# A change to a kernel

A Trainium2 kernel in raw Bass. Each change is traced through the code before it is run; then its result is given, and at the end why.

## The inputs

From the reference program:

~~~python
D_MODEL = 1024
BATCH = 1
SEQ = 256
DEPTH = 2
MIX = D_MODEL
A_WIDTH = MIX // 2
M_WIDTH = MIX - A_WIDTH
A_HEADS = 4
A_DH = A_WIDTH // (2 * A_HEADS)
A_DV = 2 * A_DH
M_HEADS = 4
M_DH = M_WIDTH // M_HEADS
CONV_K = 4
CHUNK = 64
Q_BLOCK = 128
N_BUCKETS = 32
MAX_DIST = 128
D_FF = (7 * D_MODEL) // 2
N_EXPERTS = 8
TOP_K = 2
EPS = 1e-6
IN_SIZES = (A_WIDTH, A_WIDTH, A_WIDTH, M_WIDTH, M_WIDTH, M_WIDTH, M_WIDTH, M_HEADS, M_HEADS)
IN_W = sum(IN_SIZES)
IN_SPLITS = tuple(int(s) for s in np.cumsum(IN_SIZES)[:-1])
kernel_name = "hymba_diffattn_mlstm_moe_trunk"
F32 = jnp.float32
_drawn_inputs = setup_inputs
def setup_inputs(seed: int = 0) -> dict:
    key = jax.random.key(seed)
    ks = jax.random.split(key, 24)
    n_dense = (DEPTH + 1) // 2
    n_moe = DEPTH // 2
    D = D_MODEL
    nrm = jax.random.normal
    gate_b = jnp.stack([
        0.1 * nrm(ks[8], (DEPTH, M_HEADS), F32),
        jnp.linspace(3.0, 6.0, M_HEADS, dtype=F32)[None, :] + 0.1 * nrm(ks[9], (DEPTH, M_HEADS), F32),
    ], axis=1)
    return {
        "x": nrm(ks[0], (BATCH, SEQ, D), F32),
        "c": nrm(ks[1], (BATCH, D), F32),
        "rel_bias": 0.5 * nrm(ks[2], (N_BUCKETS, A_HEADS), F32),
        "ada_w": 0.5 * D ** -0.5 * nrm(ks[3], (DEPTH, D, 6 * D), F32),
        "ada_b": 0.02 * nrm(ks[4], (DEPTH, 6 * D), F32),
        "norm_g": 1.0 + 0.05 * nrm(ks[5], (DEPTH, 4, D), F32),
        "w_in": D ** -0.5 * nrm(ks[6], (DEPTH, D, IN_W), F32),
        "gate_b": gate_b,
        "conv_w": CONV_K ** -0.5 * nrm(ks[10], (DEPTH, CONV_K, 2 * M_WIDTH), F32),
        "conv_b": 0.02 * nrm(ks[11], (DEPTH, 2 * M_WIDTH), F32),
        "lam_vec": 0.1 * nrm(ks[12], (DEPTH, 4, A_DH), F32),
        "attn_norm_g": 1.0 + 0.05 * nrm(ks[13], (DEPTH, A_DV), F32),
        "mlstm_norm_g": 1.0 + 0.05 * nrm(ks[14], (DEPTH, M_WIDTH), F32),
        "w_out": MIX ** -0.5 * nrm(ks[15], (DEPTH, MIX, D), F32),
        "ffn_w1": D ** -0.5 * nrm(ks[16], (n_dense, D, D_FF), F32),
        "ffn_w3": D ** -0.5 * nrm(ks[17], (n_dense, D, D_FF), F32),
        "ffn_w2": D_FF ** -0.5 * nrm(ks[18], (n_dense, D_FF, D), F32),
        "router_w": D ** -0.5 * nrm(ks[19], (n_moe, D, N_EXPERTS), F32),
        "moe_w1": D ** -0.5 * nrm(ks[20], (n_moe, N_EXPERTS, D, D_FF), F32),
        "moe_w3": D ** -0.5 * nrm(ks[21], (n_moe, N_EXPERTS, D, D_FF), F32),
        "moe_w2": D_FF ** -0.5 * nrm(ks[22], (n_moe, N_EXPERTS, D_FF, D), F32),
    }
def setup_inputs(seed=0):
    import zlib
    import numpy as np
    out = dict(_drawn_inputs(seed))
    spreads = {}
    factors = {'conv_b': 5.485}
    for name, (base, spread) in spreads.items():
        noise = np.random.default_rng([zlib.crc32(name.encode()), seed]).standard_normal(out[name].shape)
        drawn = base * np.exp(spread * noise) if base else spread * noise
        out[name] = jnp.asarray(drawn.astype(out[name].dtype))
    for name, factor in factors.items():
        out[name] = (out[name] * factor).astype(out[name].dtype)
    return out
~~~

## The kernel

This version passes the check below. Parts that the changes do not touch are left out, as marked.

~~~python
import math
from contextlib import ExitStack
import numpy as np
import concourse.bass as bass
from concourse import mybir
F32 = mybir.dt.float32
F32R = mybir.dt.float32r
I32 = mybir.dt.int32
U32 = mybir.dt.uint32
ACT = mybir.ActivationFunctionType
ALU = mybir.AluOpType
AX = mybir.AxisListType.X
P = 128
S = 256
NT = S // P
D = 1024
KT = D // P
L = 2
H = 4
DH = 64
DFF = 3584
NE = 8
NC = 512
NCH = DFF // NC
N_BUCKETS, MAX_DIST = 32, 128
EPS = 1e-6
NEG = -1e30
RAW = 14
MOE_RAW = 21
SPLIT = 4
QW = 1024
GROUPS = [("gate", 0), ("up", 0)]
# ... lines 33 to 40 left out
W_IN = [("mq", 1536), ("mk", 2048), ("mv", 2560), ("mo", 3072), ("aq", 0), ("ak", 512), ("av", 1024)]
# ... lines 42 to 69 stand in the diff
    k[:, 0:128] = np.eye(P)
# ... lines 71 to 89 left out
def trunk(nc, x, c, rel_bias, ada_w, ada_b, norm_g, w_in, gate_b, conv_w, conv_b, lam_vec, attn_norm_g,
          mlstm_norm_g, w_out, ffn_w1, ffn_w3, ffn_w2, router_w, moe_w1, moe_w3, moe_w2, tables, out):
    with ExitStack() as ctx:
        def sb(name, shape, dt=F32):
            return ctx.enter_context(nc.sbuf_tensor(name, shape, dt))
        sems = {}
        def sem(name):
            if name not in sems:
                sems[name] = ctx.enter_context(nc.semaphore(name))
            return sems[name]
        raw = sb("raw", [P, RAW, QW])
        w_hi = sb("w_hi", [P, SPLIT, QW], F32R)
        w_lo = sb("w_lo", [P, SPLIT, QW], F32R)
        hT_hi = sb("hT_hi", [P, KT, S], F32R)
        hT_lo = sb("hT_lo", [P, KT, S], F32R)
# ... lines 105 to 108 left out
        K = sb("K", [P, 1536])
        grow = sb("grow", [P, 3, D])
        biasT = sb("biasT", [P, H, S])
        colT = sb("colT", [P, 3, P])
        cact = sb("cact", [P, KT])
        cT = sb("cT", [P, KT])
        modcol = sb("modcol", [P, 48])
# ... lines 116 to 118 left out
        gw_hi = sb("gw_hi", [P, KT, 8], F32R)
        gw_lo = sb("gw_lo", [P, KT, 8], F32R)
        gbias = sb("gbias", [H, 4])
        lamc = sb("lamc", [P, 8])
        eps = sb("eps", [P, 1])
        small = sb("small", [P, 64])
        att = sb("att", [P, H, 8])
        area = sb("area", [P, 13568])
        ident, negm, before, iota, ones = (K[:, i * P:(i + 1) * P] for i in range(5))
        onehot = K[0:N_BUCKETS + 1, 640:1024]
        headsel = K[0:H, 1024:1536]
        def part(at, *shape):
            n = int(np.prod(shape))
            v = area[:, at:at + n]
            if len(shape) == 2:
                v = v.rearrange("p (a b) -> p a b", a=shape[0])
            if len(shape) == 3:
                v = v.rearrange("p (a b c) -> p a b c", a=shape[0], b=shape[1])
            return v
        qk = part(0, 2 * H, S)
# ... lines 139 to 145 left out
        aT = part(10496, 2, 384)
# ... lines 147 to 153 stand in the diff
        ytmp0 = part(6144, D)
        ytmp1 = part(8192, D)
        ngb = part(9216, 4, D)
# ... lines 157 to 170 stand in the diff
        ranks = routing[:, 0:18].rearrange("p (a b) -> p a b", a=NT)
        sel = routing[:, 18:36].rearrange("p (a b) -> p a b", a=NT)
        gates = routing[:, 36:54].rearrange("p (a b) -> p a b", a=NT)
        lg = routing[:, 54:70].rearrange("p (a b) -> p a b", a=NT)
        top = routing[:, 70:86].rearrange("p (a b) -> p a b", a=NT)
# ... lines 176 to 182 stand in the diff
        PS = ctx.enter_context(nc.psum_tensor("PS", [P, 8, 512], F32))
        scratch = nc.dram_tensor("bias_rows_dram", [H, P, 384], F32)
        def source(p, q):
            kind, l, n = p
            if kind == "ada":
                return ada_w[l].rearrange("(k p) n -> p k n", p=P)[:, 2 * q:2 * q + 2, n * NC:(n + 1) * NC]
            if kind == "in":
                at = W_IN[n][1]
                return w_in[l].rearrange("(k p) n -> p k n", p=P)[:, 2 * q:2 * q + 2, at:at + NC]
            if kind == "out":
                return w_out[l].rearrange("(k p) n -> p k n", p=P)[:, 2 * q:2 * q + 2, n * NC:(n + 1) * NC]
            return hidden_source(ffn_w1[0], ffn_w3[0], ffn_w2[0], n, q)
# ... lines 195 to 200 left out
        def raw_slot(i, wide):
            v = raw[:, i % RAW, :]
            return v if wide else v.rearrange("p (k n) -> p k n", k=2)
# ... lines 204 to 207 left out
        class Pass:
# ... lines 209 to 211 left out
            def _v(self, base, per):
                base += per * NE * self.round
# ... lines 214 to 229 stand in the diff
                return self._v(n, 1)
# ... lines 231 to 237 left out
        def gw_load(eng, n):
            w = w_in[n].rearrange("(k p) n -> p k n", p=P)[:, :, GATE_COL:GATE_COL + 8] if n < L else \
                router_w[0].rearrange("(k p) n -> p k n", p=P)
            eng.dma_start(gw[:], w).then_inc(sem("gw_loaded"), 16)
# ... lines 242 to 254 stand in the diff
                dst = moe_slot(q) if what == "down" else moe_slot(q).rearrange("p (k n) -> p k n", k=2)
                sync.wait_ge(sem("raw_used"), free)
# ... lines 257 to 265 left out
                            sync.wait_ge(sem("hT_lo_done"), TURNS)
# ... lines 267 to 284 left out
                sync.dma_start(out[0, i * P:(i + 1) * P, :], xs[:, i, :]).then_inc(sem("out_stored"), 16)
# ... lines 286 to 314 stand in the diff
                               ).then_inc(sem(f"pool_loaded{i % 2}"), 16)
            rows = len(POOL_ADA) * KT
# ... lines 317 to 322 stand in the diff
            for h in range(H):
                skew = bass.AP(scratch, h * P * 384 + P - 1, [[383, P], [1, S]])
                pool.dma_start(biasT[:, h, :], skew).then_inc(sem("bias_loaded"), 16)
            for i in range(rows):
                m, k = i // KT, i % KT
                row, acc = pool_w[:, i % 2, :], accp[:, m % 2, :]
# ... lines 329 to 335 stand in the diff
                    nc.gpsimd.tensor_scalar(row, row, cact[:, k:k + 1], None, ALU.mult).then_inc(sem("pool_scaled"), 1)
                    pool.wait_ge(sem("pool_scaled"), i + 1)
                    nc.gpsimd.tensor_tensor(acc, acc, row, ALU.add).then_inc(sem("pool_added"), 1)
                    pool.wait_ge(sem("pool_added"), i - m)
# ... lines 340 to 350 left out
        def _(act):
# ... lines 352 to 357 stand in the diff
            def after(ins):
                done[0] += 1
                ins.then_inc(sem("act_step"), 1)
                act.wait_ge(sem("act_step"), done[0])
            def hi_quarter(src, w, w_free):
                if w_free is not None:
# ... lines 364 to 371 stand in the diff
                nc.scalar.activation(dst, src, ACT.Sqrt, bias=eps[:, 0:1], scale=scale).then_inc(sem("root_done"), 1)
# ... lines 373 to 387 left out
                    act.wait_ge(sem("turned"), t)
                    if t > 2:
                        act.wait_ge(sem("hT_lo_done"), t - 2)
# ... lines 391 to 403 left out
            nc.scalar.activation(colT[:, 2, 0:10], PS[:, 4, 2 * P:2 * P + 10], ACT.Copy).then_inc(sem("cols_ready"), 1)
            act.wait_ge(sem("bias_rows"), 1)
            nc.scalar.activation(brows, PS[:, 0:4, 0:384], ACT.Copy).then_inc(sem("bias_rows_copied"), 1)
            act.wait_ge(sem("lam_sums"), 1)
            nc.scalar.activation(lamc[:, 0:4], small[:, 8:12], ACT.Exp).then_inc(sem("lam_exp"), 1)
# ... lines 409 to 418 stand in the diff
# ... lines 419 to 425 left out
            def silu_conv(l, half):
                act.wait_ge(sem("conv_done"), 2 * l + half + 1)
                v = qk[:, 4 * half:4 * half + 4, :]
                nc.scalar.activation(v, v, ACT.Silu).then_inc(sem("qk_ready"), 1)
# ... lines 430 to 443 left out
# ... lines 444 to 452 stand in the diff
# ... lines 453 to 488 left out
# ... lines 489 to 495 stand in the diff
                split_turned(lambda k: modA[:, 1, k:k + 1], lambda k: modcol[:, 24 + k:25 + k],
                             ("late_cols_taken", 1) if l else ("ada_taken", 10))
            def extras(ps, q):
                for ch in range(NCH):
                    if q == LAST_Q[("gate", ch)] + SPLIT:
                        act.wait_ge(sem("w_used"), ps.split(LAST_Q[("gate", ch)]))
# ... lines 502 to 515 left out
            act.wait_ge(sem("w_used"), dense.split(PASS_Q - 1))
# ... lines 517 to 549 left out
                            act.wait_ge(sem("w_used"), ps.split(LAST_Q[("up", NCH - 1)]))
# ... lines 551 to 553 left out
                    act.wait_ge(sem("w_used"), ps.split(PASS_Q - 1))
# ... lines 555 to 563 left out
        def _(dve):
            done = [0]
            def after(ins):
                done[0] += 1
                ins.then_inc(sem("dve_step"), 1)
                dve.wait_ge(sem("dve_step"), done[0])
            def lo_quarter(src, w, hi):
                dve.wait_ge(sem("hi_ready"), hi)
# ... lines 572 to 578 stand in the diff
                dve.wait_ge(sem("root_done"), roots[0])
                after(nc.vector.reciprocal(dst, src))
            def normalise():
                for i in range(NT):
                    invert_root(small[:, 4 + i:5 + i], small[:, 2 + i:3 + i])
                    nc.vector.tensor_scalar(xn[:, i, :], xs[:, i, :], small[:, 4 + i:5 + i], None,
                                            ALU.mult).then_inc(sem("xn_ready"), 1)
            turns = [0]
            def split_turned():
                for b in range(4):
                    turns[0] += 1
# ... lines 590 to 614 stand in the diff
                after(nc.vector.tensor_tensor(grow[:, g, half], PS[:, bank, :], grow[:, g, half], ALU.add))
                return nc.vector.tensor_tensor(grow[:, g, half], grow[:, g, half], ngb[:, gain, half], ALU.mult)
            def mod_columns(l, n, count, bank):
                c = slice(4 * n, 4 * (n + count))
                after(nc.vector.tensor_tensor(modcol[:, c], PS[:, bank, c],
                                              colT[:, 1, 48 * l + c.start:48 * l + c.stop], ALU.add))
            def mod_scale(l, sub):
                at, s = 8 * (4 * l + 2 * sub), 8 * (1 + 3 * sub)
# ... lines 623 to 660 stand in the diff
                    dve.wait_ge(sem("gates_done"), n)
                after(nc.vector.tensor_copy(gw_hi[:], gw[:]))
# ... lines 663 to 669 stand in the diff
# ... lines 670 to 742 left out
            def mixer(l):
# ... lines 744 to 761 stand in the diff
# ... lines 762 to 781 left out
                for i in range(NT):
                    nc.vector.tensor_tensor(heads(xn[:, i, 0:NC]), heads(xn[:, i, 0:NC]),
                                            wide(small[:, 24 + 4 * i:28 + 4 * i]), ALU.mult)
                    nc.vector.tensor_tensor(heads(xn[:, i, NC:D]), heads(xn[:, i, NC:D]),
                                            wide(mroot[:, 4 * i:4 * i + 4]), ALU.mult).then_inc(sem("mixed_ready"), 1)
                split_turned()
# ... lines 788 to 798 stand in the diff
                    if q == LAST_Q[("up", ch)] + SPLIT:
                        dve.wait_ge(sem("w_used"), ps.split(LAST_Q[("up", ch)]))
# ... lines 801 to 804 left out
                    if q == turn_after(ch) + SPLIT:
                        dve.wait_ge(sem("sT_hi_done"), ps.chunk(ch))
                        for b in range(ps.blocks):
                            ins = nc.vector.tensor_tensor(sT_lo[:, :, b * P:(b + 1) * P],
# ... lines 809 to 828 stand in the diff
                    ada_take(n - 1)
# ... lines 830 to 839 left out
            nxt = 0
            for g in range(len(GROUPS)):
                for q in range(4):
# ... lines 843 to 849 stand in the diff
# ... lines 850 to 861 left out
# ... lines 862 to 869 stand in the diff
# ... lines 870 to 875 left out
            nc.vector.tensor_tensor(sel[:, :, 0:NE], pick[:, 0], pick[:, 1], ALU.add).then_inc(sem("sel_ready"), 1)
# ... lines 877 to 936 left out
        def _(pe):
            def three(dst, a_hi, a_lo, b_hi, b_lo, start, stop):
                nc.tensor.matmul(dst, a_hi, b_hi, start=start, stop=False, skip_group_check=True)
                nc.tensor.matmul(dst, a_hi, b_lo, start=False, stop=False, skip_group_check=True)
                return nc.tensor.matmul(dst, a_lo, b_hi, start=False, stop=stop, skip_group_check=True)
# ... lines 942 to 947 left out
            def turn(src_sem, counts):
# ... lines 949 to 951 left out
                    pe.wait_ge(sem("hT_lo_done"), turned[0])
                if turned[0] == 8:
                    pe.wait_ge(sem("ada_taken"), 10)
                if turned[0] == 12:
                    pe.wait_ge(sem("late_rows_taken"), 3)
                for b in range(4):
                    for j in range(2):
                        for i in range(NT):
                            k = 2 * b + j
                            ins = nc.tensor.transpose(PS[:, b, j * S + i * P:j * S + (i + 1) * P],
# ... lines 962 to 983 stand in the diff
                return ins
# ... lines 985 to 996 stand in the diff
# ... lines 997 to 1016 left out
                    pe.wait_ge(sem("conv_done"), 2 * l + m + 1)
                else:
                    pe.wait_ge(sem("in_out"), 5 * l + m - 1)
            def mlstm_logits(l, h):
# ... lines 1021 to 1023 left out
                else:
                    pe.wait_ge(sem("qk_ready"), 2 * (l + 1))
                    if l == 0:
                        pe.wait_ge(sem("ada_taken"), 8)
                    else:
                        pe.wait_ge(sem("late_rows_taken"), 6)
                nm = grows[:, 0, :]
                hs = headsel[:, h * P:(h + 1) * P]
# ... lines 1032 to 1034 left out
                mm(PS[:, 4, S:384], ident, negm, False, True).then_inc(sem("decay_logits"), 1)
                mm(PS[:, 5, 0:S], qk[:, H + h, 0:P], qk[:, h, :])
                mm(PS[:, 5, S:384], qk[:, H + h, P:S], qk[:, h, P:S]).then_inc(sem("mqk_done"), 1)
            def mlstm_sums(l, h):
# ... lines 1039 to 1043 left out
                for i in range(NT):
                    for dst, rhs in ((PS[:, 6 + i, h * P:(h + 1) * P], vh),
# ... lines 1046 to 1048 left out
                        else:
                            mm(dst, Sw[:, P:S], rhs(0), True, False)
# ... lines 1051 to 1058 stand in the diff
                    for q in range(4):
                        for h in range(H):
                            if 4 * (n - 4) + q == DECAY_AT[h]:
# ... lines 1062 to 1083 stand in the diff
                            mm(PS[:, 7, 8 * i:8 * i + 4], grows[:, 4, i * P:(i + 1) * P], ident[0:H, 0:H])
# ... lines 1085 to 1087 left out
                for h in range(H + 1):
# ... lines 1089 to 1101 left out
                    if h >= 1:
# ... lines 1103 to 1116 left out
                        for cc in range(2):
                            o = PS[:, 4 + g, 2 * cc * P:2 * (cc + 1) * P]
                            mm(o[:, 0:P], aT[:, cc, 0:P], vh(0))
                            mm(o[:, P:S], aT[:, cc, P:S], vh(0), True, False)
# ... lines 1121 to 1142 stand in the diff
                    pe.wait_ge(sem("sT_lo_done"), ps.chunk(ch))
# ... lines 1144 to 1157 left out
                ins.then_inc(sem("w_used"), 1)
# ... lines 1159 to 1167 left out
            pe.wait_ge(sem("rows_loaded"), 16 * 6)
# ... lines 1169 to 1171 left out
            pe.wait_ge(sem("relb_ready"), 1)
# ... lines 1173 to 1178 left out
            for n in range(4):
                ada_reduce(n)
# ... lines 1181 to 1187 stand in the diff
                ins = columns(acc1[:, LATE_ADA.index((1, n)), :], n, 0)
            ins.then_inc(sem("late_cols_summed"), 1)
            late_rows(2, ((1, 4, 3),))
            pe.wait_ge(sem("x_added"), 4)
# ... lines 1192 to 1198 stand in the diff
            mm(PS[:, 6, 24:32], before, sel[:, 1, 0:NE], False, True)
            mm(PS[:, 6, 32:40], ones, sel[:, 0, 0:NE], True, False)
            mm(PS[:, 6, 32:40], ones, sel[:, 1, 0:NE], False, True).then_inc(sem("ranks_done"), 1)
# ... lines 1202 to 1260 left out
~~~

## The check

Each version is built for the chip and then run in the instruction-level simulator with its race detector on. The run must end, and the outputs must be finite and agree with the reference within bounds. A version can fail by a data race, a semaphore race, a deadlock, NaN or inf, wrong values, a read of memory that it has not written, or a refusal by the build. The simulator fills memory that was never written with NaN and refuses most reads of bytes that still belong to an earlier tile. The race detector takes semaphore waits and drains, with what follows from them, as order. Queue order serves between TensorE's matmuls and transposes, except in the row-tile case below; on another engine it does not order a compute instruction's write after an earlier compute instruction's read, whatever the distance. It also counts as data races, when nothing orders them, two engines on one PSUM bank and 32-partition quadrant, reads included; two matmuls from different row tiles of one tiling mode into one bank and quadrant; and two Pool instructions in which different Q7 cores both read or both write the same 16 partitions, the cores being counted from each operand's start partition. A wait on an engine's compute instruction covers its earlier compute instructions. Most reads of SBUF or PSUM bytes last written under another tensor's name are refused, padding included.

## Change 1, to the kernel above

~~~diff
--- before.py
+++ after.py
@@ -42,28 +42,40 @@
 GATE_COL = 3584
 FEATURE_MAJOR = ("mq", "mk", "aq", "ak")
 DECAY_AT = (1, 3, 5, 7)
-PLAN = [("ada", 0, n) for n in range(4)]
-PLAN += [("in", 0, i) for i in range(len(W_IN))] + [("out", 0, 0), ("out", 0, 1)]
+ADA_BESIDE = {0: 4, 1: 5, 5: 6}
+POOL_ADA = (7, 8, 9)
+ADA_ORDER = [0, 1, 2, 3, 4, 5, 7, 8, 9, 6]
 LATE_ADA = [(0, 10), (0, 11)] + [(1, n) for n in range(12)]
-_a = 0
-for _i in range(len(GROUPS)):
-    PLAN += [("ffn", 0, _i)]
-    if _i % 3 != 2:
-        PLAN += [("ada", *LATE_ADA[_a])]
-        _a += 1
-assert _a == len(LATE_ADA)
-POOL_ADA = (4, 5, 6, 7, 8, 9)
 TURNS = 4 * 6
-PLAN += [("in", 1, i) for i in range(len(W_IN))] + [("out", 1, 0), ("out", 1, 1)]
+def plan():
+    late = iter(LATE_ADA)
+    for n in range(4):
+        for q in range(4):
+            yield ("ada", 0, n), q
+    for l in range(L):
+        for n in range(len(W_IN)):
+            for q in range(4):
+                if l == 0 and n in ADA_BESIDE:
+                    yield ("ada", 0, ADA_BESIDE[n]), q
+                yield ("in", l, n), q
+        for n in range(2):
+            for q in range(4):
+                yield ("out", l, n), q
+        if l == 0:
+            for i in range(len(GROUPS)):
+                for q in range(4):
+                    yield ("ffn", 0, i), q
+                if i % 3 != 2:
+                    p = ("ada", *next(late))
+                    for q in range(4):
+                        yield p, q
+PLAN = list(plan())
 RAW_AT, SPLIT_AT = {}, {}
-_r = _w = 0
-for _p in PLAN:
-    RAW_AT[_p] = _r
-    _r += 4
+for _p, _q in PLAN:
+    RAW_AT[_p, _q] = len(RAW_AT)
     if _p[0] != "ada":
-        SPLIT_AT[_p] = _w
-        _w += 4
-RAW_MOE, SPLIT_MOE = _r, _w
+        SPLIT_AT[_p, _q] = len(SPLIT_AT)
+RAW_MOE, SPLIT_MOE = len(RAW_AT), len(SPLIT_AT)
 def shape_constants():
     k = np.zeros((P, 1536), np.float32)
     p = np.arange(P)
@@ -147,7 +159,8 @@
         grows = area[0:H, 8960:8960 + 8 * S].rearrange("p (a b) -> p a b", a=8)
         hidden = part(7168, NT, NC)
         htmp = part(5120, 2, NC)
-        acc0 = part(2048, 2, NC)
+        acc0 = part(4096, 2, NC)
+        acc6 = grow[:, 1, 0:NC]
         accp = part(7936, 2, NC)
         acc1 = part(0, len(LATE_ADA), NC)
         pool_w = part(11264, 2, NC)
@@ -157,14 +170,15 @@
         tabs = part(9216, 3, P)
         lamrow = part(9728, 8, DH)
         brows = part(0, H, 384)
-        relb = area[0:N_BUCKETS + 1, 4096:4608].rearrange("p (a b) -> p a b", a=H)
-        lamp = part(4608, 4, DH)
+        relb = area[0:N_BUCKETS + 1, 2048:2560].rearrange("p (a b) -> p a b", a=H)
+        lamp = part(2560, 4, DH)
         y_sb = part(0, NT, D)
         ye_sb = part(2048, D)
         xg = part(3072, D)
         disp = part(4096, NT, P)
         comb = part(4352, NT, P)
         combT = part(4608, S)
+        lgT = area[0:NE, 4096:4096 + S]
         routing = sb("routing", [P, 160])
         midx = sb("midx", [P, NT, 8], U32)
         flag = sb("flag", [P, 1], I32)
@@ -176,7 +190,6 @@
         topi = routing[:, 86:102].rearrange("p (a b) -> p a b", a=NT)
         pick = routing[:, 102:134].rearrange("p (n a b) -> p n a b", n=2, a=NT)
         tw = routing[:, 134:150]
-        gsb = sb("gsb", [P, NT, 8])
         acol = sb("acol", [P, NT, 8])
         mstat = sb("mstat", [P, 24])
         dn, msq, mroot = mstat[:, 0:8], mstat[:, 8:16], mstat[:, 16:24]
@@ -214,16 +227,16 @@
                 return base if self.e is None else self.e * per + base
             def raw(self, q):
                 if self.e is None:
-                    return RAW_AT[("ffn", 0, q // 4)] + q % 4 + 1
+                    return RAW_AT[("ffn", 0, q // 4), q % 4] + 1
                 return self._v(RAW_MOE + q + 1, PASS_Q)
             def moe_loaded(self, q):
                 return self._v(16 * (q // MOE_RAW + 1), 16 * PASS_Q // MOE_RAW)
             def split(self, q):
                 if self.e is None:
-                    return SPLIT_AT[("ffn", 0, q // 4)] + q % 4 + 1
+                    return SPLIT_AT[("ffn", 0, q // 4), q % 4] + 1
                 return self._v(SPLIT_MOE + q + 1, PASS_Q)
             def split_static(self, q):
-                return (SPLIT_AT[("ffn", 0, 0)] if self.e is None else SPLIT_MOE) + q
+                return (SPLIT_AT[("ffn", 0, 0), 0] if self.e is None else SPLIT_MOE) + q
             def chunk(self, ch):
                 return self._v(self.chunks_before + ch + 1, NCH)
             def expert(self, n=1):
@@ -242,13 +255,11 @@
         block = ctx.enter_context(nc.Block())
         @block.sync
         def _(sync):
-            for p in PLAN:
-                for q in range(4):
-                    r = RAW_AT[p] + q
-                    if r >= RAW:
-                        sync.wait_ge(sem("raw_used"), r - RAW + 1)
-                    wide = p[0] == "ffn" and GROUPS[p[2]][0] == "down"
-                    sync.dma_start(raw_slot(r, wide), source(p, q)).then_inc(sem(f"raw_loaded{r % RAW}"), 16)
+            for r, (p, q) in enumerate(PLAN):
+                if r >= RAW:
+                    sync.wait_ge(sem("raw_used"), r - RAW + 1)
+                wide = p[0] == "ffn" and GROUPS[p[2]][0] == "down"
+                sync.dma_start(raw_slot(r, wide), source(p, q)).then_inc(sem(f"raw_loaded{r % RAW}"), 16)
             def expert_load(e, q, free):
                 w1, w3, w2 = (w[0, bass.ds(e, 1)].rearrange("o a b -> (o a) b") for w in (moe_w1, moe_w3, moe_w2))
                 what = GROUPS[q // 4][0]
@@ -286,29 +297,18 @@
             sync.wait_ge(sem("out_stored"), 16 * NT)
         @block.gpsimd
         def _(pool):
-            for src, t, at in (
-                (attn_norm_g, 2, 0),
-                (mlstm_norm_g.rearrange("l (n p) -> (l n) p", p=P), 2, 2),
-                (norm_g.rearrange("l f (n p) -> (l f n) p", p=P), 0, 0),
-                (ada_b.rearrange("l (n p) -> (l n) p", p=P), 1, 0),
-                (conv_w.rearrange("l f (n p) -> (l f n) p", p=P), 0, 64),
-                (conv_b.rearrange("l (n p) -> (l n) p", p=P), 1, 96),
-            ):
-                n = src.shape[0]
-                pool.dma_start(tabs[at:at + n, t, :], src).then_inc(sem("rows_loaded"), 16)
             pool.dma_start(lamc[0:N_BUCKETS, 4:4 + H], rel_bias).then_inc(sem("rel_loaded"), 16)
+            gw_load(pool, 0)
             pool.dma_start(lamrow, lam_vec.rearrange("l f d -> (l f) d").partition_broadcast(P)
                            ).then_inc(sem("lam_loaded"), 16)
             pool.dma_start(gbias[:], gate_b.rearrange("l t h -> h (l t)"), allow_slow_non_contiguous=True
                            ).then_inc(sem("gbias_loaded"), 16)
-            gw_load(pool, 0)
             def gate_row_loads(l, sub, g, n):
                 at = (2 + 3 * sub) * D
                 pool.dma_start(grow[:, g, :], ada_b[l, at:at + D].partition_broadcast(P)
                                ).then_inc(sem(f"grow_loaded{2 * l + sub}"), 16)
                 pool.dma_start(ngb[:, n, :], norm_g[l, 1 + 2 * sub, :].partition_broadcast(P)
                                ).then_inc(sem(f"grow_loaded{2 * l + sub}"), 16)
-            gate_row_loads(0, 0, 0, 3)
             def ada_row(i):
                 n, k = POOL_ADA[i // KT], i % KT
                 pool.dma_start(pool_w[:, i % 2, :], ada_w[0, k * P:(k + 1) * P, n * NC:(n + 1) * NC]
@@ -317,6 +317,7 @@
             pool.wait_ge(sem("cact_ready"), 1)
             for i in range(2):
                 ada_row(i)
+            gate_row_loads(0, 0, 0, 3)
             pool.wait_ge(sem("bias_rows_copied"), 1)
             pool.dma_start(scratch[:, :, :].rearrange("h p n -> p h n"), brows).then_inc(sem("bias_stored"), 16)
             pool.wait_ge(sem("bias_stored"), 16)
@@ -329,7 +330,7 @@
                 pool.wait_ge(sem(f"pool_loaded{i % 2}"), 16 * (i // 2 + 1))
                 if k == 0:
                     if m >= 2:
-                        pool.wait_ge(sem("ada_summed"), 4 + m - 1)
+                        pool.wait_ge(sem("ada_summed"), ADA_ORDER.index(POOL_ADA[m - 2]) + 1)
                     nc.gpsimd.tensor_scalar(acc, row, cact[:, k:k + 1], None, ALU.mult).then_inc(sem("pool_scaled"), 1)
                     pool.wait_ge(sem("pool_scaled"), i + 1)
                 else:
@@ -352,6 +353,16 @@
             act.dma_start(cT[:], c.rearrange("b (n p) -> p (b n)", p=P), allow_slow_non_contiguous=True
                           ).then_inc(sem("c_loaded"), 16)
             act.dma_start(K[:], tables).then_inc(sem("tables_loaded"), 16)
+            for src, t, at in (
+                (attn_norm_g, 2, 0),
+                (mlstm_norm_g.rearrange("l (n p) -> (l n) p", p=P), 2, 2),
+                (norm_g.rearrange("l f (n p) -> (l f n) p", p=P), 0, 0),
+                (ada_b.rearrange("l (n p) -> (l n) p", p=P), 1, 0),
+                (conv_w.rearrange("l f (n p) -> (l f n) p", p=P), 0, 64),
+                (conv_b.rearrange("l (n p) -> (l n) p", p=P), 1, 96),
+            ):
+                n = src.shape[0]
+                act.dma_start(tabs[at:at + n, t, :], src).then_inc(sem("rows_loaded"), 16)
             for i in range(NT):
                 act.dma_start(xs[:, i, :], x[0, i * P:(i + 1) * P, :]).then_inc(sem(f"x_loaded{i}"), 16)
             done = [0]
@@ -364,8 +375,8 @@
                     act.wait_ge(sem("w_used"), w_free)
                 nc.scalar.activation(w_hi[:, w % SPLIT, :], src, ACT.Copy).then_inc(sem("hi_ready"), 1)
             def plan_quarter(p, q):
-                w = SPLIT_AT[p] + q
-                r = RAW_AT[p] + q
+                w = SPLIT_AT[p, q]
+                r = RAW_AT[p, q]
                 act.wait_ge(sem(f"raw_loaded{r % RAW}"), 16 * (r // RAW + 1))
                 hi_quarter(raw[:, r % RAW, :], w, w - SPLIT + 1 if w >= SPLIT else None)
             def root(dst, src, n, scale):
@@ -409,10 +420,8 @@
             def evacuate(l, n):
                 name = W_IN[n][0]
                 b = 2 * (n % 2)
-                act.wait_ge(sem("w_used"), SPLIT_AT[("in", l, n)] + 4)
+                act.wait_ge(sem("w_used"), SPLIT_AT[("in", l, n), 3] + 1)
                 two = PS[:, b:b + 2, :]
-                if name in ("mq", "mk"):
-                    return silu_conv(l, 0 if name == "mq" else 1)
                 if name == "aq":
                     ins = nc.scalar.activation(aqT.rearrange("p a b -> p (a b)").rearrange("p (a b) -> p a b", a=2),
                                                two, ACT.Copy, scale=float(DH) ** -0.5)
@@ -444,9 +453,11 @@
             def mixer(l):
                 for n in range(len(W_IN)):
                     for q in range(4):
-                        if q == 3 and n > 0:
+                        if q == 3 and n > 2:
                             evacuate(l, n - 1)
-                        if q == 3 and n == 2:
+                        if q == 0 and n in (3, 4):
+                            silu_conv(l, n - 3)
+                        if q == 1 and n == 2:
                             log_forget(l)
                         for h in range(H):
                             if 4 * (n - 4) + q == DECAY_AT[h] + 3:
@@ -489,7 +500,7 @@
                 for n in range(2):
                     for q in range(4):
                         plan_quarter(("out", l, n), q)
-                act.wait_ge(sem("w_used"), SPLIT_AT[("out", l, 1)] + 4)
+                act.wait_ge(sem("w_used"), SPLIT_AT[("out", l, 1), 3] + 1)
                 norm_tokens(lambda i: PS[:, 4 + 2 * i:6 + 2 * i, :], lambda i: xn[:, i, :].rearrange("p (a b) -> p a b", a=2),
                             None, None)
                 norm_tokens(lambda i: xs[:, i, :], lambda i: xn[:, i, :], ("x_added",) * 2, (4 * l + 1, 4 * l + 2))
@@ -572,7 +583,7 @@
                 nc.vector.tensor_tensor(w_lo[:, w % SPLIT, :], src, w_hi[:, w % SPLIT, :],
                                         ALU.subtract).then_inc(sem("raw_used"), 1)
             def plan_quarter(p, q):
-                lo_quarter(raw[:, (RAW_AT[p] + q) % RAW, :], SPLIT_AT[p] + q, SPLIT_AT[p] + q + 1)
+                lo_quarter(raw[:, RAW_AT[p, q] % RAW, :], SPLIT_AT[p, q], SPLIT_AT[p, q] + 1)
             roots = [0]
             def invert_root(dst, src):
                 roots[0] += 1
@@ -590,25 +601,27 @@
                     dve.wait_ge(sem("hT_hi_done"), turns[0])
                     nc.vector.tensor_tensor(hT_lo[:, 2 * b:2 * b + 2, :], htmp[:, b % 2, :].rearrange("p (k n) -> p k n", k=2),
                                             hT_hi[:, 2 * b:2 * b + 2, :], ALU.subtract).then_inc(sem("hT_lo_done"), 1)
-            def ada_sum(l, n):
-                late = (l, n) in LATE_ADA
-                acc = acc1[:, LATE_ADA.index((l, n)), :] if late else acc0[:, n % 2, :]
-                if not late and n >= 2:
+            def ada_acc(l, n):
+                if (l, n) in LATE_ADA:
+                    return acc1[:, LATE_ADA.index((l, n)), :]
+                return acc0[:, n % 2, :] if n < 6 else acc6
+            def ada_sum(l, n, q):
+                acc = ada_acc(l, n)
+                if l == 0 and q == 0 and 2 <= n < 6:
                     dve.wait_ge(sem("ada_summed"), n - 1)
-                for q in range(4):
-                    r = RAW_AT[("ada", l, n)] + q
-                    dve.wait_ge(sem(f"raw_loaded{r % RAW}"), 16 * (r // RAW + 1))
-                    v = raw_slot(r, False)
-                    for j in range(2):
-                        k = 2 * q + j
-                        if k == 0:
-                            ins = nc.vector.tensor_scalar(acc, v[:, j, :], cact[:, k:k + 1], None, ALU.mult)
-                        else:
-                            ins = nc.vector.scalar_tensor_tensor(acc, v[:, j, :], cact[:, k:k + 1], acc, ALU.mult, ALU.add)
-                        if j == 0:
-                            after(ins)
-                    ins.then_inc(sem("raw_used"), 1)
-                    dve.wait_ge(sem("raw_used"), r + 1)
+                r = RAW_AT[("ada", l, n), q]
+                dve.wait_ge(sem(f"raw_loaded{r % RAW}"), 16 * (r // RAW + 1))
+                v = raw_slot(r, False)
+                for j in range(2):
+                    k = 2 * q + j
+                    if k == 0:
+                        ins = nc.vector.tensor_scalar(acc, v[:, j, :], cact[:, k:k + 1], None, ALU.mult)
+                    else:
+                        ins = nc.vector.scalar_tensor_tensor(acc, v[:, j, :], cact[:, k:k + 1], acc, ALU.mult, ALU.add)
+                    if j == 0:
+                        after(ins)
+                ins.then_inc(sem("raw_used"), 1)
+                dve.wait_ge(sem("raw_used"), r + 1)
             def gate_row(l, n, bank, g, gain):
                 sub, half = (0 if n // 2 == 2 else 1), slice((n % 2) * NC, (n % 2 + 1) * NC)
                 dve.wait_ge(sem(f"grow_loaded{2 * l + sub}"), 32)
@@ -623,38 +636,39 @@
                 return nc.vector.scalar_tensor_tensor(modA[:, sub, :], modcol[:, s:s + 8], 1.0, colT[:, 0, at:at + 8],
                                                       ALU.add, ALU.mult)
             def ada_take(n):
-                dve.wait_ge(sem("ada_summed"), n + 1)
+                dve.wait_ge(sem("ada_summed"), ADA_ORDER.index(n) + 1)
                 if n // 2 == 2:
                     ins = gate_row(0, n, 5, 0, 3)
                 else:
-                    mod_columns(0, n, 1, 0 if n >= 8 else 4)
-                    if n in (3, 9):
+                    c = slice(4 * n, 4 * n + 4)
+                    ins = nc.vector.tensor_tensor(modcol[:, c], PS[:, 0 if n >= 6 and n != 7 else 4, c],
+                                                  colT[:, 1, c], ALU.add)
+                    if n in (3, 6):
+                        after(ins)
                         ins = mod_scale(0, 0 if n == 3 else 1)
-                    else:
-                        ins = nc.vector.tensor_copy(small[:, 62:63], modcol[:, 4 * n:4 * n + 1])
                 ins.then_inc(sem("ada_taken"), 1)
             def late_row(m, l, n, bank, g, gain):
                 dve.wait_ge(sem("late_rows_summed"), m)
                 gate_row(l, n, bank, g, gain).then_inc(sem("late_rows_taken"), 1)
                 dve.wait_ge(sem("late_rows_taken"), m)
-            def conv(l, half):
-                dve.wait_ge(sem("w_used"), SPLIT_AT[("in", l, half)] + 4)
-                if l == 0:
-                    dve.wait_ge(sem("bias_stored"), 16)
-                for tap in range(4):
-                    for j in range(4):
-                        n = 4 * half + j
-                        psv = PS[:, 2 * half + j // 2, (j % 2) * S:(j % 2 + 1) * S]
-                        wt = colT[:, 0, 64 + (4 * l + 3 - tap) * 8 + n:65 + (4 * l + 3 - tap) * 8 + n]
-                        if tap == 0:
-                            ins = nc.vector.tensor_scalar(qk[:, n, :], psv, wt, colT[:, 1, 96 + 8 * l + n:97 + 8 * l + n],
-                                                          ALU.mult, ALU.add)
-                        else:
-                            ins = nc.vector.scalar_tensor_tensor(qk[:, n, tap:S], psv[:, 0:S - tap], wt, qk[:, n, tap:S],
-                                                                 ALU.mult, ALU.add)
-                    if tap < 3:
-                        after(ins)
-                ins.then_inc(sem("conv_done"), 1)
+            def conv(l, half, tap):
+                if tap == 0:
+                    dve.wait_ge(sem("w_used"), SPLIT_AT[("in", l, half), 3] + 1)
+                    if l == 0:
+                        dve.wait_ge(sem("bias_stored"), 16)
+                else:
+                    dve.wait_ge(sem("tap_done"), 3 * (2 * l + half) + tap)
+                for j in range(4):
+                    n = 4 * half + j
+                    psv = PS[:, 2 * half + j // 2, (j % 2) * S:(j % 2 + 1) * S]
+                    wt = colT[:, 0, 64 + (4 * l + 3 - tap) * 8 + n:65 + (4 * l + 3 - tap) * 8 + n]
+                    if tap == 0:
+                        ins = nc.vector.tensor_scalar(qk[:, n, :], psv, wt, colT[:, 1, 96 + 8 * l + n:97 + 8 * l + n],
+                                                      ALU.mult, ALU.add)
+                    else:
+                        ins = nc.vector.scalar_tensor_tensor(qk[:, n, tap:S], psv[:, 0:S - tap], wt, qk[:, n, tap:S],
+                                                             ALU.mult, ALU.add)
+                ins.then_inc(sem("tap_done" if tap < 3 else "conv_done"), 1)
             def split_gates(n, l):
                 dve.wait_ge(sem("gw_loaded"), 16 * (n + 1))
                 if n:
@@ -663,7 +677,7 @@
                 nc.vector.tensor_tensor(gw_lo[:], gw[:], gw_hi[:], ALU.subtract).then_inc(sem("gw_split"), 1)
             zi, zf, lnf, cum, a_row, run_max, stab = (grows[:, i, :] for i in (0, 1, 2, 3, 4, 5, 6))
             def gate_rows_in(l):
-                dve.wait_ge(sem("gate_rows"), l + 1)
+                dve.wait_ge(sem("gates_done"), l + 1)
                 after(nc.vector.memset(grows[:, 7, :], 1.0))
                 nc.vector.tensor_scalar(zi, PS[0:H, 7, 0:S], gbias[:, 2 * l:2 * l + 1], None, ALU.add)
                 nc.vector.tensor_scalar(zf, PS[0:H, 7, S:2 * S], gbias[:, 2 * l + 1:2 * l + 2], None, ALU.add
@@ -744,18 +758,17 @@
                 split_gates(l, l)
                 for n in range(len(W_IN)):
                     for q in range(4):
-                        if q == 3 and n in (1, 2):
-                            conv(l, n - 1)
-                        if q == 1 and n == 1:
-                            dve.wait_ge(sem("gates_done"), l + 1)
-                            nc.vector.tensor_copy(gsb[:], PS[:, 6, 0:16].rearrange("p (a b) -> p a b", a=NT)
-                                                  ).then_inc(sem("gates_copied"), 1)
-                        if q == 2 and n == 2:
+                        for half in range(2):
+                            if 0 <= 4 * (n - half - 1) + q - 3 < 4:
+                                conv(l, half, 4 * (n - half - 1) + q - 3)
+                        if q == 0 and n == 2:
                             gate_rows_in(l)
-                        if q == 1 and n == 3:
+                        if q == 3 and n == 3:
                             gate_chain(l)
-                        if l == 0 and q == 3 and 1 <= n <= 4:
-                            ada_take(4 + n - 1)
+                        if l == 0 and q == 1 and 3 <= n <= 5:
+                            ada_take((4, 5, 7)[n - 3])
+                        if l == 0 and n in ADA_BESIDE:
+                            ada_sum(0, ADA_BESIDE[n], q)
                         if q == 2 and n == 4:
                             dve.wait_ge(sem("gate_cols"), l + 1)
                             nc.vector.tensor_copy(acol[:], PS[:, 7, 0:16].rearrange("p (a b) -> p a b", a=NT)
@@ -788,11 +801,10 @@
                 for n in range(2):
                     for q in range(4):
                         plan_quarter(("out", l, n), q)
+                        if l == 0 and n == 1 and q > 0:
+                            ada_take((8, 9, 6)[q - 1])
                 post(l, 0, lambda i: PS[:, 4 + 2 * i:6 + 2 * i, :], 2 * l)
                 normalise()
-                if l == 0:
-                    ada_take(8)
-                    ada_take(9)
                 split_turned()
             def extras(ps, q):
                 for ch in range(NCH):
@@ -809,20 +821,25 @@
                                                           PS[:, ps.up_bank(b), :].rearrange("p (a b) -> p a b", a=4),
                                                           sT_hi[:, :, b * P:(b + 1) * P], ALU.subtract)
                         ins.then_inc(sem("sT_lo_done"), 1)
+            def relative_bias():
+                nc.vector.memset(relb[32:33, :, :], 1.0)
+                dve.wait_ge(sem("rel_loaded"), 16)
+                nc.vector.tensor_copy(relb[0:N_BUCKETS, :, :],
+                                      lamc[0:N_BUCKETS, 4:4 + H].unsqueeze(2).to_broadcast([N_BUCKETS, H, P])
+                                      ).then_inc(sem("relb_ready"), 1)
+            def lambda_sums():
+                dve.wait_ge(sem("lam_loaded"), 16)
+                lv = lamrow.rearrange("p (a b) d -> p a b d", b=2)
+                after(nc.vector.tensor_tensor(lamp, lv[:, :, 0, :], lv[:, :, 1, :], ALU.mult))
+                nc.vector.tensor_reduce(small[:, 8:12], lamp, AX, ALU.add).then_inc(sem("lam_sums"), 1)
             nc.vector.memset(eps[:], EPS).then_inc(sem("eps_ready"), 1)
-            nc.vector.memset(relb[32:33, :, :], 1.0)
-            dve.wait_ge(sem("rel_loaded"), 16)
-            nc.vector.tensor_copy(relb[0:N_BUCKETS, :, :],
-                                  lamc[0:N_BUCKETS, 4:4 + H].unsqueeze(2).to_broadcast([N_BUCKETS, H, P])
-                                  ).then_inc(sem("relb_ready"), 1)
-            dve.wait_ge(sem("lam_loaded"), 16)
-            lv = lamrow.rearrange("p (a b) d -> p a b d", b=2)
-            after(nc.vector.tensor_tensor(lamp, lv[:, :, 0, :], lv[:, :, 1, :], ALU.mult))
-            nc.vector.tensor_reduce(small[:, 8:12], lamp, AX, ALU.add).then_inc(sem("lam_sums"), 1)
             dve.wait_ge(sem("cact_ready"), 1)
             for n in range(4):
-                ada_sum(0, n)
+                for q in range(4):
+                    ada_sum(0, n, q)
                 if n == 0:
+                    relative_bias()
+                    lambda_sums()
                     normalise()
                     dve.wait_ge(sem("cols_ready"), 1)
                 else:
@@ -843,7 +860,8 @@
                     extras(dense, 4 * g + q)
                     plan_quarter(("ffn", 0, g), q)
                 if g % 3 != 2:
-                    ada_sum(*LATE_ADA[nxt])
+                    for q in range(4):
+                        ada_sum(*LATE_ADA[nxt], q)
                     nxt += 1
             late_row(1, 0, 10, 1, 1, 0)
             late_row(2, 0, 11, 2, 1, 0)
@@ -862,8 +880,10 @@
             mixer(1)
             split_gates(2, None)
             dve.wait_ge(sem("gates_done"), 3)
+            nc.vector.tensor_copy(lgT, PS[0:NE, 6, 0:S]).then_inc(sem("logit_rows"), 1)
             nc.vector.memset(routing[:, 0:54], 0.0)
-            after(nc.vector.tensor_copy(lg, PS[:, 6, 0:16].rearrange("p (a b) -> p a b", a=NT)))
+            dve.wait_ge(sem("logits_turned"), 1)
+            after(nc.vector.tensor_copy(lg, PS[:, 7, 0:16].rearrange("p (a b) -> p a b", a=NT)))
             for i in range(NT):
                 after(nc.vector.max(top[:, i, :], lg[:, i, :]))
                 after(nc.vector.max_index(midx[:, i, :], top[:, i, :], lg[:, i, :]))
@@ -962,22 +982,22 @@
                                                       xn[:, i, k * P:(k + 1) * P], ident)
                     ins.then_inc(sem("turned"), 1)
                     turned[0] += 1
-            def split_ready():
-                pe.wait_ge(sem("hT_lo_done"), turned[0])
+            def split_ready(q=3):
+                pe.wait_ge(sem("hT_lo_done"), turned[0] - 3 + max(q, 1))
             def ada_reduce(n):
-                if n < 4:
-                    pe.wait_ge(sem("raw_used"), RAW_AT[("ada", 0, n)] + 4)
-                    acc = acc0[:, n % 2, :]
-                else:
-                    m = n - 4
+                if n in POOL_ADA:
+                    m = POOL_ADA.index(n)
                     pe.wait_ge(sem("pool_added"), (KT - 1) * (m + 1))
                     acc = accp[:, m % 2, :]
+                else:
+                    pe.wait_ge(sem("raw_used"), RAW_AT[("ada", 0, n), 3] + 1)
+                    acc = acc0[:, n % 2, :] if n < 6 else acc6
                 if n:
-                    pe.wait_ge(sem("ada_taken"), n)
+                    pe.wait_ge(sem("ada_taken"), ADA_ORDER.index(n))
                 if n // 2 == 2:
                     mm(PS[:, 5, :], ones, acc).then_inc(sem("ada_summed"), 1)
                 else:
-                    columns(acc, n, 0 if n >= 8 else 4).then_inc(sem("ada_summed"), 1)
+                    columns(acc, n, 0 if n >= 6 and n != 7 else 4).then_inc(sem("ada_summed"), 1)
             def columns(acc, n, bank):
                 for j in range(4):
                     ins = mm(PS[:, bank, 4 * n + j:4 * n + j + 1], acc[:, j * P:(j + 1) * P], ones[:, 0:1])
@@ -985,12 +1005,13 @@
             def late_rows(first, rows):
                 for m, (l, n, bank) in enumerate(rows):
                     mm(PS[:, bank, :], ones, acc1[:, LATE_ADA.index((l, n)), :]).then_inc(sem("late_rows_summed"), 1)
-            def small_columns(l):
+            def small_rows(l, dsts):
                 pe.wait_ge(sem("gw_split"), l + 1)
-                for i in range(NT):
+                n = 8 // len(dsts)
+                for i, dst in enumerate(dsts):
+                    c = slice(i * n, (i + 1) * n)
                     for k in range(KT):
-                        ins = three(PS[:, 6, 8 * i:8 * i + 8], hT_hi[:, k, i * P:(i + 1) * P], hT_lo[:, k, i * P:(i + 1) * P],
-                                    gw_hi[:, k, :], gw_lo[:, k, :], k == 0, k == KT - 1)
+                        ins = three(dst, gw_hi[:, k, c], gw_lo[:, k, c], hT_hi[:, k, :], hT_lo[:, k, :], k == 0, k == KT - 1)
                 ins.then_inc(sem("gates_done"), 1)
             def token_quarter(w, q, banks):
                 hi, lo = split_view(w)
@@ -1051,8 +1072,6 @@
                             ins = mm(dst, Sw[:, S:384], rhs(1), False, True)
                 ins.then_inc(sem("mlstm_sums"), 1)
             def mixer(l):
-                split_ready()
-                small_columns(l)
                 for n, (name, _) in enumerate(W_IN):
                     piece_free(l, n)
                     b = 2 * (n % 2)
@@ -1062,22 +1081,19 @@
                                 mlstm_logits(l, h)
                             if 4 * (n - 4) + q == DECAY_AT[h] + 1:
                                 mlstm_sums(l, h)
-                        w = SPLIT_AT[("in", l, n)] + q
-                        pe.wait_ge(sem("raw_used"), RAW_AT[("in", l, n)] + q + 1)
+                        w = SPLIT_AT[("in", l, n), q]
+                        pe.wait_ge(sem("raw_used"), RAW_AT[("in", l, n), q] + 1)
+                        if n == 0:
+                            split_ready(q)
                         if name in FEATURE_MAJOR:
                             ins = feature_quarter(w, q, b)
                         else:
                             ins = token_quarter(w, q, (b, b + 1))
                         ins.then_inc(sem("w_used"), 1)
-                    if n == 1:
-                        pe.wait_ge(sem("gates_copied"), l + 1)
-                        for t in range(2):
-                            for i in range(NT):
-                                ins = nc.tensor.transpose(PS[0:H, 7, t * S + i * P:t * S + (i + 1) * P],
-                                                          gsb[:, i, 4 * t:4 * t + 4], ident)
-                        ins.then_inc(sem("gate_rows"), 1)
-                    if l == 0 and n < 4:
-                        ada_reduce(4 + n)
+                    if n == 0:
+                        small_rows(l, [PS[0:H, 7, 0:S], PS[0:H, 7, S:2 * S]])
+                    if l == 0 and 1 <= n < 4:
+                        ada_reduce((4, 5, 7)[n - 1])
                     if n == 3:
                         pe.wait_ge(sem("gate_ready"), l + 1)
                         for i in range(NT):
@@ -1121,22 +1137,24 @@
                             ins = mm(o[:, P:S], aT[:, cc, S:384], vh(1), False, True)
                         ins.then_inc(sem("attn_out"), 1)
                 turn("mixed_ready", (NT * l + 1, NT * l + 2))
-                split_ready()
                 for n in range(2):
                     for q in range(4):
-                        w = SPLIT_AT[("out", l, n)] + q
-                        pe.wait_ge(sem("raw_used"), RAW_AT[("out", l, n)] + q + 1)
+                        w = SPLIT_AT[("out", l, n), q]
+                        pe.wait_ge(sem("raw_used"), RAW_AT[("out", l, n), q] + 1)
+                        if n == 0:
+                            split_ready(q)
                         token_quarter(w, q, (4 + n, 6 + n)).then_inc(sem("w_used"), 1)
-                if l == 0:
-                    ada_reduce(8)
-                    ada_reduce(9)
+                    if l == 0 and n == 0:
+                        for m in (8, 9, 6):
+                            ada_reduce(m)
                 turn("xn_ready", (4 * l + 3, 4 * l + 4))
-                split_ready()
             def hidden_quarter(ps, q):
                 what, ch = GROUPS[q // 4]
                 qq = q % 4
                 w = ps.split_static(q)
                 pe.wait_ge(sem("raw_used"), ps.raw(q))
+                if ps.e is None and q < 4:
+                    split_ready(q)
                 if qq == 0 and what == "up" and ch > 0:
                     pe.wait_ge(sem("sT_lo_done"), ps.chunk(ch - 1))
                 if qq == 0 and what == "down" and ch == NCH - 1:
@@ -1181,7 +1199,7 @@
             mixer(0)
             for q in range(PASS_Q):
                 hidden_quarter(dense, q)
-            pe.wait_ge(sem("raw_used"), RAW_AT[("in", 1, 0)])
+            pe.wait_ge(sem("raw_used"), RAW_AT[("in", 1, 0), 0])
             pe.wait_ge(sem("sT_lo_done"), NCH)
             late_rows(0, ((0, 10, 1), (0, 11, 2)))
             for n in (0, 1, 2, 3, 6, 7, 8, 9):
@@ -1192,7 +1210,12 @@
             late_rows(3, ((1, 5, 4), (1, 10, 5), (1, 11, 7)))
             turn("xn_ready", (5, 6))
             mixer(1)
-            small_columns(2)
+            split_ready()
+            small_rows(2, [PS[0:NE, 6, 0:S]])
+            pe.wait_ge(sem("logit_rows"), 1)
+            for i in range(NT):
+                ins = nc.tensor.transpose(PS[:, 7, 8 * i:8 * i + 8], lgT[:, i * P:(i + 1) * P], ident[0:NE, 0:NE])
+            ins.then_inc(sem("logits_turned"), 1)
             pe.wait_ge(sem("sel_ready"), 1)
             mm(PS[:, 6, 16:24], before, sel[:, 0, 0:NE])
             mm(PS[:, 6, 24:32], ones, sel[:, 0, 0:NE], True, False)
~~~

### Trace

**Step 1, the diff hunk by hunk.**
- Schedule: `PLAN` becomes (piece, quarter) pairs. ADA pieces 4, 5, 6 load beside "in" pieces 0, 1, 5; `POOL_ADA` is 7, 8, 9; `ADA_ORDER` is 0,1,2,3,4,5,7,8,9,6.
- Views: `acc0` to 4096, `acc6` in `grow[:, 1]`, `relb` to 2048, `lamp` to 2560, `lgT` added, `gsb` removed.
- `Pass`, sync, `plan_quarter`, `evacuate`: indexed by (piece, quarter).
- Pool: table loads go to the Act queue, `gate_row_loads` moves later, accumulator wait by `ADA_ORDER`.
- Act: `silu_conv` at n=3 and 4, q=0; `log_forget` at n=2, q=1.
- DVE: `ada_sum` per quarter, `conv` per tap with `tap_done`, `ada_take` re-timed, `gate_rows_in` on `gates_done`, router logits through `lgT`.
- PE: `ada_reduce` re-timed, `small_rows` replaces `small_columns`, `split_ready(q)` per quarter, transposed logits in bank 7.

**Step 2, plan order against `raw_used`.** Does the count keep the plan's order? For l=0, n=0 the plan yields ("ada",0,4),q and then ("in",0,0),q. The DVE calls `ada_sum(0, 4, q)` inside the same q trip. Its numbers r run 16, 18, 20, 22, with the "in" quarters at 17, 19, 21, 23. The call that splits the "in" quarter is in left-out lines. `dve.wait_ge(sem("raw_used"), r + 1)` needs the earlier numbers already counted, which an ada-then-in order gives. No disagreement is visible.

**Step 3, the moved views.** `acc0` covers 4096 to 5120 and `htmp` starts at 5120. `relb` ends at 2560, `lamp` covers 2560 to 2816, and `brows` ends at 1536. These setup views are disjoint. The tabs (9216 to 9600), `lamrow` (9728 to 10240), `pool_w` (11264 to 12288) and the early `ngb[:, 3]` (12288 to 13312) do not meet. Reuse of `acc0` for n=4 waits `ada_summed` >= 3, which covers the reduction of n=2. What the mixer keeps at 4096 is in left-out lines.

**Step 4, conv by taps.** Half 0 runs taps 0 to 3 at (n,q) = (1,3), (2,0), (2,1), (2,2). Half 1 runs at (2,3), (3,0), (3,1), (3,2). They never share a trip. For l=0, half 0 waits `tap_done` 1, 2, 3. Half 1 waits 4, 5, 6 after three more increments. The last tap raises `conv_done`, on which PE's piece n=2 (banks 0 and 1) and `silu_conv` wait. Of PE's work, reaching (2,2) needs nothing later than weight slots freed by piece 1, so no cycle arises here.

**Step 5, partial turns and gate rows.** At n=0, q=0, `split_ready(0)` waits `turned[0] - 2`, so two blocks are done. Those blocks occupied banks 0 and 1, which are exactly the banks piece 0 writes; q=2 and q=3 then wait for blocks 3 and 4. `small_rows` runs after q=3 and writes `PS[0:H, 7, ...]`, two groups of 256 columns one after the other. The second group's start clears the bits of the bank, but the first group has finished and its data stays, as the Trainium skill's PSUM page states. `gate_rows_in` waits `gates_done` >= l+1.

**Step 6, counting `ada_taken` through mixer 0.** Only `ada_take` increments it.
- Before the mixer, n=0..3 give 4.
- In the mixer, `if l == 0 and q == 1 and 3 <= n <= 5: ada_take((4, 5, 7)[n - 3])` gives 5 at n=3, 6 at n=4 and 7 at n=5.
- The remaining takes are `ada_take((8, 9, 6)[q - 1])` in the output projection, n=1, q=1, 2, 3, giving 8, 9, 10.

In the old code, `ada_take(4 + n - 1)` at n=1..4, q=3 reached 8 at n=4.

**Step 7, who waits on those counts?** `ada_reduce` uses `ADA_ORDER.index(n)`: 4 for n=4, 5 for n=5, 6 for n=7, 7 for n=8, 8 for n=9, 9 for n=6. These match. `turn` at `turned[0] == 8` waits 10, reached before the third turn.

Among the other waiters printed is one in `mlstm_logits`, and no hunk touches it: `if l == 0:` then `pe.wait_ge(sem("ada_taken"), 8)`. Is it reachable at l=0? It sits in an `else` whose condition is left out, beside `pe.wait_ge(sem("qk_ready"), 2 * (l + 1))`. The inner test on l implies that the branch is taken for l=0. With `DECAY_AT = (1, 3, 5, 7)`, head 0 comes at n=4, q=1 and head 3 at n=5, q=3. Whichever head takes the branch, the call lies inside mixer 0's input pieces.

**Step 8, can the eighth take come first?** `ada_take(8)` waits `ada_summed` >= `ADA_ORDER.index(8) + 1` = 8. The eighth `ada_summed` comes from `ada_reduce(8)`, which PE issues after the four quarters of ("out", 0, 0). PE runs its stream in order and stands at `mlstm_logits`, inside the input pieces, before attention and before "out". So PE waits for `ada_taken` 8, the DVE's eighth take waits for `ada_summed` 8, and that increment lies behind PE's own wait. At most 7 takes can be counted. The cycle does not depend on timing.

**Step 9, a weaker form of the same place.** Even the seventh take, at n=5, q=1, comes after Act's n=5 work, where Act has a step at `DECAY_AT[0] + 3`, that is n=5, q=0. Its body is left out, so nothing is concluded; step 8 suffices.

**Step 10, remaining places.**
- `mod_scale(0, 1)` at n=6 reads `modcol` 32 to 39 written by takes 8 and 9. `after(ins)` waits on a later DVE instruction, which covers them.
- Bank 0 use by n=8, 9, 6 follows `split_ready(3)` and alternates with `ada_taken`.
- `acc6` against the load into `grow[:, 1]`: the load's wait is in left-out lines, so this stays open, but it matters only if the load is issued before the hang.
- The router: `logit_rows` orders the `lgT` copy before the transposes, and `logits_turned` orders the read of bank 7.

**Step 11, weighing.** The printed count shows a wait for 8 where only 7 increments can precede it, on every schedule. No certain race or unwritten read appears before that point in the printed lines. An earlier race through unseen area layouts is possible but unsupported. The forecast is a hang in the first mixer, with PE held in `mlstm_logits`.

Verdict before the run: it deadlocks (chance of passing: 3 in 100).

### Result

The version deadlocked.

~~~text
DeadlockException: Deadlock detected!
simulate(): machine quiescent with 40 timeline(s) still parked — deadlock:
  core 0 I-157: parked on SemWait { wait: SyncWait { sync_type: semaphore, id: 114, ant_name: Some("raw_used"), wait_mode: sem_ge_imm, wait_value: Some(46), wait_reg: None }, receive_overhead_ns: 0 }
  core 0 I-2178: parked on SemWait { wait: SyncWait { sync_type: semaphore, id: 155, ant_name: Some("x_added"), wait_mode: sem_ge_imm, wait_value: Some(2), wait_reg: None }, receive_overhead_ns: 8 }
  core 0 I-2311: parked on SemWait { wait: SyncWait { sync_type: semaphore, id: 182, ant_name: Some("decay_logits"), wait_mode: sem_ge_imm, wait_value: Some(1), wait_reg: None }, receive_overhead_ns: 4 }
  core 0 I-4444: parked on SemWait { wait: SyncWait { sync_type: semaphore, id: 184, ant_name: Some("decay_done"), wait_mode: sem_ge_imm, wait_value: Some(1), wait_reg: None }, receive_overhead_ns: 11 }
  core 0 I-6978: parked on SemWait { wait: SyncWait { sync_type: semaphore, id: 172, ant_name: Some("ada_taken"), wait_mode: sem_ge_imm, wait_value: Some(8), wait_reg: None }, receive_overhead_ns: 29 }
[cut]
~~~

## Trying a fix

Steps 8 and 9 found this: `ada_taken` parks at 8, though banks 4 and 5 need takes 4, 5 and 7 only, so 7. The likely DVE wait, `decay_done` 1, hangs on Act's `decay_logits` 1 and precedes (5,1); take 7 must therefore move into piece 4.

~~~diff
--- before.py
+++ after.py
@@ -766,6 +766,6 @@
                         if q == 3 and n == 3:
                             gate_chain(l)
-                        if l == 0 and q == 1 and 3 <= n <= 5:
-                            ada_take((4, 5, 7)[n - 3])
+                        if l == 0 and (n, q) in ((3, 1), (4, 1), (4, 3)):
+                            ada_take((4, 5, 7)[n - 3 + q // 3])
                         if l == 0 and n in ADA_BESIDE:
                             ada_sum(0, ADA_BESIDE[n], q)
@@ -1046,5 +1046,5 @@
                     pe.wait_ge(sem("qk_ready"), 2 * (l + 1))
                     if l == 0:
-                        pe.wait_ge(sem("ada_taken"), 8)
+                        pe.wait_ge(sem("ada_taken"), 7)
                     else:
                         pe.wait_ge(sem("late_rows_taken"), 6)
~~~

Take 7 at (4,3) needs `ada_summed` 7, which PE raises after piece 3, once take 5 at (4,1) has made the count 6. PE can then wait for 7 at (4,1), because the DVE reaches (4,3) with weight slots freed by piece 3. Takes 8, 9 and 6 still bring the count to 10. The remaining risk is a race that the hang hid, through unseen views over `acc0` or the load over `acc6`; it looks smaller than the gain. Chance of passing: 75 in 100.

The patched version passed the check.

The run confirms that 7 is reachable at PE's wait and that no hidden fault stops the simulator; the patched version was not run on a chip. This cures the fault: takes 4, 5 and 7 still drain banks 4 and 5. It gives up only the later place of take 7. "Steps 8 and 9 found this" overstates step 9, which concluded nothing. "must therefore move into piece 4" is too strong: the lowered wait needs the take before the DVE's likely stop at n=5, q=0, and no other place for it was tried. The DVE's stop was a guess at left-out lines. The two hunks were not tested apart.

## Why change 1 failed

A wait for a count is sound only if every increment up to that count can happen without the waiting engine's own later instructions. The rule comes from each engine's in-order stream.

Before the change, `ada_take(4 + n - 1)` at n=4, q=3 made the eighth take, and all four reductions had already been issued by then. A take inside piece 4 also came before Act's step at n=5, q=0.

The code decides the cycle. A chip would hang too (not run): the hang page of the Trainium skill names unsatisfiable semaphore waits.

The trace in hindsight. The forecast was right; steps 6 to 8 decided it, and they hold. The limit of 7 in steps 8 and 11 is a safe bound; the message's `raw_used` wait for 46 implies a count of 45, which puts the DVE likely at n=5, q=0, with 6 takes. Step 9 rested on left-out lines and pointed at that stop; lowering the wait alone would likely have left the hang. Steps 2 and 4 leaned on left-out lines for the "in" split and `piece_free`. The doubt about the load into `grow[:, 1]` under `acc6` was not settled by the deadlock; the patched version passed with `acc6` unchanged, so the check found no race there.

To carry over. When counted increments are moved later or reordered, list every wait on that semaphore, untouched ones included, and check that each value can be reached before the waiting engine's own later work is needed. Lowering the value is sound only if the buffers or banks it guarded are still drained, as with banks 4 and 5 here.
